# A change to a kernel

A Trainium2 kernel in raw Bass. Each change is traced through the code before it is run; then its result is given, and at the end why.

## The inputs

From the reference program:

~~~python
D_MODEL = 1024
BATCH = 1
SEQ = 256
DEPTH = 2
N_EVEN = (DEPTH + 1) // 2
N_ODD = DEPTH // 2
EPS = 1e-6
ROPE_THETA = 10000.0
D_FF = -(-(8 * D_MODEL) // (3 * 256)) * 256
CONV_WIDTH = D_MODEL // 2
POOL_WIDTH = D_MODEL - CONV_WIDTH
POOL_WINDOWS = (2, 4, 8, 16)
POOL_GROUP = POOL_WIDTH // len(POOL_WINDOWS)
SHORT_CONV_K = 3
EVEN_IN = 3 * CONV_WIDTH + POOL_WIDTH
HEAD_DIM = 64
NSA_WIDTH = D_MODEL // 2
NSA_HEADS = NSA_WIDTH // HEAD_DIM
NSA_KV_GROUPS = 2
GROUP_SIZE = NSA_HEADS // NSA_KV_GROUPS
KV_WIDTH = NSA_KV_GROUPS * HEAD_DIM
CMP_BLOCK = 32
CMP_STRIDE = 16
CMP_HIDDEN = 4 * HEAD_DIM
SEL_BLOCK = 64
N_SELECT = 8
WINDOW = 512
Q_BLOCK = 128
FORCE_SCORE = 1e4
NEG = -1e30
TINY = 1e-30
CONF_WIDTH = D_MODEL - NSA_WIDTH
CONF_K = 31
ODD_PARTS = (NSA_WIDTH, KV_WIDTH, KV_WIDTH, KV_WIDTH, KV_WIDTH, KV_WIDTH, KV_WIDTH,
             3 * NSA_HEADS, 2 * CONF_WIDTH)
ODD_IN = sum(ODD_PARTS)
DEPTH_2 = 1
W_BR = D_MODEL // 2
N_BRANCH = 3
MOBA_BLOCK = 256
def setup_inputs(seed=0):
    out = dict(first_inputs(seed))
    for name, value in second_inputs(seed + 1).items():
        if name != "x":
            out[name + "_2"] = value
    return out
def setup_inputs(seed=0):
    import zlib
    import numpy as np
    out = dict(_drawn_inputs(seed))
    spreads = {}
    factors = {'q_norm': 8.0,
     'k_norm': 8.0,
     'cmp_pos': 5.177,
     'conf_dw_b': 6.494,
     'conf_ln_g': 5.13,
     'conf_ln_b': 8.0,
     'ln_g_2': 8.0,
     'qk_g_2': 8.0,
     'sinks_2': 59.579,
     'rel_bias_2': 3.526}
    for name, (base, spread) in spreads.items():
        noise = np.random.default_rng([zlib.crc32(name.encode()), seed]).standard_normal(out[name].shape)
        drawn = base * np.exp(spread * noise) if base else spread * noise
        out[name] = jnp.asarray(drawn.astype(out[name].dtype))
    for name, factor in factors.items():
        out[name] = (out[name] * factor).astype(out[name].dtype)
    return out
~~~

## The kernel

This version passes the check below. Parts that the changes do not touch are left out, as marked.

~~~python
from contextlib import ExitStack
import numpy as np
import concourse.bass as bass
from concourse import mybir
F32 = mybir.dt.float32
F32R = mybir.dt.float32r
ALU = mybir.AluOpType
ACT = mybir.ActivationFunctionType
AX = mybir.AxisListType
P = 128
T = 256
NT = T // P
D = 1024
KC = D // P
FF = 2816
# ... lines 16 to 31 left out
FFC = 256
FSTEPS = FF // FFC
V_NORM_MIX, V_NORM_FFN, V_LN2, V_CONV_A, V_POOL_S, V_DWB, V_LNG, V_LNB, V_QK, V_POS = (
    0, 16, 32, 40, 52, 56, 60, 64, 68, 74)
V_ROWS = 106
# ... lines 37 to 89 left out
def build(nc, a, out):
    ctx = ExitStack()
    with ctx:
# ... lines 93 to 100 left out
        hhi = sb("hhi", [P, KC, T], F32R)
        hlo = sb("hlo", [P, KC, T], F32R)
        yhi = sb("yhi", [P, KC, T], F32R)
        ylo = sb("ylo", [P, KC, T], F32R)
# ... lines 105 to 112 left out
        ident = sb("ident", [P, P])
        vec = sb("vec", [P, V_ROWS])
# ... lines 115 to 119 left out
        sinv = sb("sinv", [P, NT])
# ... lines 121 to 128 left out
        ps = ctx.enter_context(nc.psum_tensor("ps", [P, 8, 512], F32))
# ... lines 130 to 147 left out
        xn = xsq[:, :, 0:D]
        sg = carve(2, 2, T)
        gu = carve(2, 2, T)
        ghi = yhi[:, 0:4, :].rearrange("p (b f) t -> p b f t", b=2)
        glo = ylo[:, 0:4, :].rearrange("p (b f) t -> p b f t", b=2)
# ... lines 153 to 175 left out
        th = carve(2, 2, T)
# ... lines 177 to 210 left out
        last = [early.at[0], carve.at[0]]
# ... lines 212 to 241 left out
        hi_ready, lo_ready, tile_used = sem("hi_ready"), sem("lo_ready"), sem("tile_used")
        x_landed, consts_landed = sem("x_landed"), sem("consts_landed")
        eps_set, zero_set = sem("eps_set"), sem("zero_set")
        vec_T, vec_ready = sem("vec_T"), sem("vec_ready")
        sq_sum, rms_inv = sem("sq_sum"), sem("rms_inv")
        xn1_ready, rows_done = sem("xn1_ready"), sem("rows_done")
        xn_ready, xn_T, h_hi, h_lo = sem("xn_ready"), sem("xn_T"), sem("h_hi"), sem("h_lo")
        x_added = sem("x_added")
# ... lines 250 to 252 left out
        y_hi, y_lo = sem("y_hi"), sem("y_lo")
# ... lines 254 to 266 left out
        silu_ready, gu_ready, gu_hi, gu_lo = sem("silu_ready"), sem("gu_ready"), sem("gu_hi"), sem("gu_lo")
# ... lines 268 to 274 left out
        th_ready, z_ready, conf_step, u_copied, u_squared, u_summed, u_mean, u_root = (
            sem("th_ready"), sem("z_ready"), sem("conf_step"), sem("u_copied"), sem("u_squared"),
# ... lines 277 to 293 left out
        fin_w, fin_v, fin_p, oacc_ready, oT_done, oT_hi, oT_lo = (
            sem("fin_w"), sem("fin_v"), sem("fin_p"), sem("oacc_ready"), sem("oT_done"), sem("oT_hi"),
            sem("oT_lo"))
# ... lines 297 to 300 left out
        N_MIX0 = 0
        N_FFN0 = N_MIX0 + len(mix0)
        N_MIX1 = N_FFN0 + 3 * FSTEPS
# ... lines 304 to 309 stand in the diff
            act.wait_ge(tile_landed[n0 % RAW], i * (16 * 6 // RAW) + 16 * (n0 // RAW + 1))
            if not isinstance(i, int) or n0 + 6 * i >= SPLIT:
                act.wait_ge(tile_used, i * 6 + (n0 - SPLIT + 1))
            nc.scalar.activation(whi[:, n0 % SPLIT, :], raw[:, n0 % RAW, :], ACT.Copy).then_inc(hi_ready, 1)
        def split_lo(dve, n0, i=0):
            if isinstance(i, int) and n0 + 6 * i >= total_tiles:
                return
            dve.wait_ge(hi_ready, i * 6 + (n0 + 1))
            nc.vector.tensor_tensor(wlo[:, n0 % SPLIT, :], raw[:, n0 % RAW, :],
                                    whi[:, n0 % SPLIT, :].bitcast(F32), ALU.subtract).then_inc(lo_ready, 1)
        def load_tile(sp, n0, src, i=0):
            if not isinstance(i, int) or n0 + 6 * i >= RAW:
                sp.wait_ge(lo_ready, i * 6 + (n0 - RAW + 1))
            sp.dma_start(raw[:, n0 % RAW, :].rearrange("p (k n) -> p k n", k=src.shape[1]),
                         src).then_inc(tile_landed[n0 % RAW], 16)
        def product(dst, l_hi, l_lo, r_hi, r_lo, first, last):
            nc.tensor.matmul(dst, l_hi, r_hi, start=first, stop=False)
            nc.tensor.matmul(dst, l_hi, r_lo, start=False, stop=False)
            return nc.tensor.matmul(dst, l_lo, r_hi, start=False, stop=last)
# ... lines 329 to 376 stand in the diff
                pool.wait_ge(sq_sum, NT * e + i + 1)
                nc.gpsimd.tensor_tensor(sinv[:, t], ssum[:, t], nhalf[:, 0:1], ALU.pow).then_inc(rms_inv, 1)
        def norm_dve(dve, e, v0):
            dve.wait_ge(rms_inv, NT * e + 1)
            nc.vector.tensor_scalar(xn[:, 0, :], x[:, 0, 0:D], sinv[:, 0:1], None, ALU.mult).then_inc(xn_ready, 1)
            if e == 0:
                dve.wait_ge(vec_T, 2)
                nc.vector.tensor_scalar(vec[:, 0:V_CONV_A], ps[:, 0, 0:V_CONV_A], float(D) ** 0.5, None,
                                        ALU.mult).then_inc(vec_ready, 1)
                nc.vector.tensor_copy(vec[:, V_CONV_A:], ps[:, 0, V_CONV_A:V_ROWS]).then_inc(vec_ready, 1)
                nc.vector.tensor_copy(dwv[:, :, :].rearrange("p k c -> p (k c)"),
# ... lines 388 to 416 stand in the diff
            return n + 3 * c + 4 if c < FSTEPS - 1 else n + 3 * c + 2
        def ffn_src(l, kind, c):
# ... lines 419 to 422 left out
        def steps_of(engine, step, tail):
            step(0, 0)
            step(1, 0)
            with engine.Fori(0, 4) as i:
                step(2, i)
                step(3, i)
            step(10, 0)
            tail()
        def ffn_sp(sp, l, n):
            def step(c, i):
# ... lines 433 to 436 left out
            steps_of(sp, step, lambda: load_tile(sp, n + 32, ffn_src(l, "d", FSTEPS - 1)))
        def ffn_act(act, l, n):
            def step(c, i):
                g, b = g_tile(n, c), 4 + 2 * (c % 2)
                split_hi(act, g + 2, i)
                act.wait_ge(tile_used, i * 6 + (g + 1))
                nc.scalar.activation(sg[:, c % 2, :, :].rearrange("p f t -> p (f t)"), ps[:, b, :],
# ... lines 444 to 453 stand in the diff
                split_lo(dve, g + 2, i)
                if c:
                    split_lo(dve, g + 3, i)
                dve.wait_ge(silu_ready, i * 2 + (FSTEPS * l + c + 1))
                dve.wait_ge(tile_used, i * 6 + (g + 2))
# ... lines 459 to 495 stand in the diff
            if n:
                pe.wait_ge(s_shifted, 2 * n)
            two = jobs[2 * p:2 * p + 2]
            for e, (qh, ql, kh, kl, bias, v, g, col) in enumerate(two):
                for part in range(3):
                    mm = nc.tensor.matmul(ps[:, e, 0:len(v) * P], ql if part == 2 else qh, kl if part == 1 else kh,
                                          start=(part == 0), stop=(part == 2))
# ... lines 503 to 560 left out
        def group_out(act, g, dst, src=lambda bank: bank):
# ... lines 562 to 589 left out
        TOK, CMP, OUT1 = N_MIX1 + 2, N_MIX1 + 9, N_MIX1 + 13
        CONF = ((N_MIX1, N_MIX1 + 1), (N_MIX1 + 7, N_MIX1 + 8))
# ... lines 592 to 594 left out
        LN_MEAN, LN_DEV, LN_SQ, LN_VAR, LN_ROOT, LN_NORM, LN_SILU, LN_LO = 24, 24, 25, 25, 26, 27, 28, 29
        GROUP_STEP = (8, 16, 24, 32)
# ... lines 597 to 605 stand in the diff
                    hi, lo = w_parts(n, 4)
                    for i in range(NT):
                        tok = slice(i * P, (i + 1) * P)
                        for k in range(4):
                            mm = product(ps[:, 4 + 2 * t + i, :], hhi[:, 4 * half + k, tok],
                                         hlo[:, 4 * half + k, tok], hi[:, k, :], lo[:, k, :],
                                         half == 0 and k == 0, half == 1 and k == 3)
                    mm.then_inc(tile_used, 1)
            n = TOK + 4
            pe.wait_ge(lo_ready, n + 1)
            pe.wait_ge(g_lo, 1)
            hi, lo = w_parts(n, KC)
            for i in range(NT):
                tok = slice(i * P, (i + 1) * P)
# ... lines 620 to 625 left out
            mm.then_inc(tile_used, 1)
            pe.wait_ge(kc_roped, 2)
            pe.wait_ge(kv_twice, 3)
            for i in range(NT):
                for c in range(4):
                    at = (c % 2) * T + i * P
                    mm = nc.tensor.transpose(ps[:, 6 + c // 2, at:at + P],
# ... lines 633 to 641 stand in the diff
                for c in range(4):
                    at = (c % 2) * T + i * P
                    mm = nc.tensor.transpose(ps[:, 4 + c // 2, at:at + P], hb[:, i, 4 + 2 * c:6 + 2 * c, :].rearrange("p e d -> p (e d)"),
                                             ident[:, :])
# ... lines 646 to 660 left out
            def out_rows(j, k0, first, last):
                n = OUT1 + j
                pe.wait_ge(lo_ready, n + 1)
                mm_rows(n, yhi, ylo, k0, first, last).then_inc(tile_used, 1)
# ... lines 665 to 673 left out
            for m in STEPS1:
                if m in CMP_STEP:
# ... lines 676 to 683 left out
                    hi, lo = w_parts(n, KC)
# ... lines 685 to 763 left out
                    channel_mean(dsq, 0)
                if m == ROWS_STEP:
# ... lines 766 to 774 stand in the diff
        def m1_loads(sp, late):
            sp.wait_ge(x_added, 4)
            if late:
                sp.wait_ge(xn_T, 12)
# ... lines 779 to 793 left out
            for dst, src in late_loads if late else early_loads:
                sp.dma_start(dst, src).then_inc(m1_late if late else m1_early, 16)
        def mix1_act(act):
            act.wait_ge(m1_early, 16 * 5)
# ... lines 798 to 805 stand in the diff
                    conf_tanh(0)
                if t == 3:
                    act.wait_ge(tile_used, TOK + 2)
# ... lines 809 to 811 left out
                if t == 5:
                    act.wait_ge(tile_used, TOK + 4)
                    for i in range(NT):
                        nc.scalar.activation(uk[:, i, 0:4, :, :].rearrange("p a g d -> p (a g d)"),
                                             ps[:, 6 + i, :], ACT.Copy).then_inc(u_copied, 1)
                if t == 6:
                    act.wait_ge(tile_used, TOK + 5)
# ... lines 819 to 821 left out
                    for i in range(NT):
# ... lines 823 to 825 left out
                        nc.scalar.activation(gth[:, i, :], ps[:, 2 + i, 256:280], ACT.Tanh,
                                             scale=0.5).then_inc(gate_tanh, 1)
# ... lines 828 to 851 left out
            for m in STEPS1:
# ... lines 853 to 868 left out
                if m - 2 in GELU_STEP:
                    kv = GELU_STEP.index(m - 2)
                    act.wait_ge(gelu_step, 5 * kv + 3)
                    nc.scalar.activation(hid[:, 3, :, :], hid[:, 3, :, :], ACT.Tanh,
                                         scale=0.7978845608028654).then_inc(gelu_tanh, 1)
# ... lines 874 to 911 left out
                if m == LN_SILU:
                    act.wait_ge(ln_norm, 1)
                    for c in range(CC):
                        nc.scalar.activation(dsq[:, c, :], zc[:, c, :], ACT.Silu,
                                             scale=vec[:, V_LNG + c:V_LNG + c + 1],
                                             bias=vec[:, V_LNB + c:V_LNB + c + 1]).then_inc(z_silu, 1)
                    act.wait_ge(z_silu, CC)
                    nc.scalar.activation(yhi[:, 4:8, :], dsq[:, :, :], ACT.Copy).then_inc(z_hi, 1)
# ... lines 920 to 926 stand in the diff
                                    ALU.subtract).then_inc(g_lo, 1)
            dve.wait_ge(zpad_set, 1)
            dve.wait_ge(half_set, 1)
            def conf_z(pair):
                dve.wait_ge(th_ready, pair + 1)
# ... lines 932 to 938 stand in the diff
                for _ in range(count):
                    s = conv_at[0]
                    if s >= last:
# ... lines 942 to 945 left out
                    if k == 0:
                        dve.wait_ge(z_ready, c + 1)
                        nc.vector.tensor_scalar(zc[:, c, :], src, w, vec[:, V_DWB + c:V_DWB + c + 1], ALU.mult,
                                                ALU.add).then_inc(conf_step, 1)
# ... lines 950 to 1082 left out
            for m in STEPS1:
# ... lines 1084 to 1143 left out
                if m == LN_LO:
                    dve.wait_ge(z_hi, 1)
                    nc.vector.tensor_tensor(ylo[:, 4:8, :], dsq[:, :, :], yhi[:, 4:8, :].bitcast(F32),
                                            ALU.subtract).then_inc(z_lo, 1)
# ... lines 1148 to 1154 stand in the diff
            def bc(ap, n, axis):
                return ap.unsqueeze(axis).broadcast_to([*ap.shape[:axis], n, *ap.shape[axis:]])
# ... lines 1157 to 1269 left out
        order, b2_tiles, uses, n_qk = [], [], 0, 0
# ... lines 1271 to 1273 left out
        for items, u in segments:
            body = []
            for kind, who, j, srcs in items:
                use0 = uses
# ... lines 1278 to 1309 left out
            if u is not None:
# ... lines 1311 to 1318 left out
                for k, e in enumerate(body):
                    mixed.append(e)
                    if e[0] == "weights":
# ... lines 1322 to 1324 left out
                        if u in BRANCH_END and done < len(steps) <= want:
                            mixed.append(("finish", BRANCH_END[u]))
# ... lines 1327 to 1332 stand in the diff
        order += [("merged", 2), ("merged", 3)]
        assert len(b2_tiles) == 51
        N_OUT2 = N_B2 + len(b2_tiles)
# ... lines 1336 to 1338 left out
        def bank(use):
            return 5 + use % 3
# ... lines 1341 to 1349 left out
                    counts[name] += 1
                    RELEASED.append((turned if name == "turned" else emptied, counts[name]))
# ... lines 1352 to 1362 stand in the diff
                    if kind in "qkvs" or kind == "kv":
                        kc = KC if kind == "kv" else 4
                        if t == 0:
                            wait_use(pe, use0 + part)
# ... lines 1367 to 1374 stand in the diff
                    elif kind == "G":
                        if part == 0:
                            wait_use(pe, use0)
                        hi, lo = w_parts(n, KC)
                        c = slice(part * P, part * P + P)
                        for k in range(KC):
                            mm = product(ps[:, bank(use0), part * T:(part + 1) * T], hi[:, k, c], lo[:, k, c],
                                         hhi[:, k, :], hlo[:, k, :], k == 0, k == KC - 1)
                    else:
                        if part == 0:
                            pe.wait_ge(br_lo, who + 1)
                        wait_use(pe, use0 + part)
                        hi, lo = w_parts(n, 4)
                        for f in range(2):
                            c = slice((2 * part + f) * P, (2 * part + f + 1) * P)
                            for k in range(4):
                                mm = product(ps[:, bank(use0 + part), f * T:(f + 1) * T], hi[:, k, c], lo[:, k, c],
                                             yhi[:, k, :], ylo[:, k, :], k == 0, k == 3)
                    if part == 1:
                        mm.then_inc(tile_used, 1)
                elif e[0] == "job":
                    _, u, m = e
                    if m == -1:
# ... lines 1398 to 1404 stand in the diff
                    raw_, width = (qraw, 4) if item[0] == "q" else (kraw, 4 if item[0] == "k" else 2)
                    pe.wait_ge(b_scaled, qk_index(item) * 2 + 2)
# ... lines 1407 to 1437 left out
        T_COUNT, at = {}, 0
# ... lines 1439 to 1457 left out
        def blk2_sp(sp):
# ... lines 1459 to 1467 left out
            for j, src in enumerate(b2_tiles):
                for u, hh in due.get(j, ()):
                    bias_load(sp, u, hh)
                load_tile(sp, N_B2 + j, src)
        def turn_part(t, item, b):
            return t[:, 0 if item[0] == "q" else 1, item[1] % 2, 2 * b:2 * b + 2, :].rearrange("p c t -> p (c t)")
        def turn_gain(item):
# ... lines 1475 to 1481 stand in the diff
                    split_hi(act, e[2] + 2)
                elif e[0] == "empty":
                    kind, who, j, use0, n0, count = e[1]
                    act.wait_ge(tile_used, n0 + count)
                    if kind in ("q", "k"):
                        dst = qraw if kind == "q" else kraw
                        if qk_index(e[1]) >= 2:
                            act.wait_ge(b_T, before_T(e[1]))
                        for i in range(NT):
                            nc.scalar.activation(dst[:, i, :], ps[:, bank(use0 + i), :], ACT.Copy).then_inc(emptied, 1)
# ... lines 1492 to 1507 left out
                    elif kind == "s":
                        for i in range(NT):
                            nc.scalar.activation(gth2[:, i, :], ps[:, bank(use0 + i), :], ACT.Tanh,
                                                 scale=0.5).then_inc(b_tanh, 1)
# ... lines 1512 to 1590 left out
        def blk2_dve(dve):
            dve.wait_ge(sink_landed, 16)
            nc.vector.tensor_scalar(nsink[:, 1, :], nsink[:, 0, :], -1.0, None, ALU.mult).then_inc(c_step, 1)
            for e in order:
# ... lines 1595 to 1605 left out
                elif e[0] == "gate":
                    kind, who, j, use0, n0, count = e[1]
# ... lines 1608 to 1611 left out
                elif e[0] == "merge":
                    kind, who, j, use0, n0, count = e[1]
# ... lines 1614 to 1628 left out
                elif e[0] == "turn":
                    _, item, use = e
                    for b in range(1 if item[0] == "kv" else 2):
                        hi, lo = turn_part(qkh, item, b), turn_part(qkl, item, b)
# ... lines 1633 to 1642 left out
                elif e[0] == "branch":
                    b = e[1]
                    dve.wait_ge(br_hi, b + 1)
                    nc.vector.tensor_tensor(ylo[:, 0:4, :], brT[:, :, :], yhi[:, 0:4, :].bitcast(F32),
                                            ALU.subtract).then_inc(br_lo, 1)
                elif e[0] == "merged":
                    r = e[1]
                    for k in range(2):
                        dve.wait_ge(m_hi, 2 * r + k + 1)
                        nc.vector.scalar_tensor_tensor(merged(ylo, hlo, r, k), macc[:, 2 * r + k, :], 0.5,
                                                       merged(yhi, hhi, r, k).bitcast(F32), ALU.mult,
# ... lines 1654 to 1660 stand in the diff
                nonlocal at
                at += 1
# ... lines 1663 to 1697 left out
        OUTPUTS = (((0, 5),), ((1, 2), (2, 3), (3, 4)), ((0, 5),))
        def scale_tile(engine, ops, b, i, scaled, at):
# ... lines 1700 to 1702 left out
            parts = [(o, comb[:, f]) for o, f in OUTPUTS[b]]
# ... lines 1704 to 1812 left out
        def _(act):
# ... lines 1814 to 1819 left out
            for t in range(8):
# ... lines 1821 to 1826 left out
                if t in (2, 5):
                    act.wait_ge(tile_used, N_MIX0 + t + 1)
                    j = t // 3
                    nc.scalar.activation(ctile[:, 2 * j:2 * j + 2, :].rearrange("p f t -> p (f t)"),
                                         ps[:, t, :], ACT.Copy).then_inc(c_copied, 1)
            act.wait_ge(half_set, 1)
            nc.scalar.activation(dwh[:, :], dwv[:, 0:PE_TAPS, 3], ACT.Copy).then_inc(dw_hi, 1)
            act.wait_ge(pool_mm, 1)
            for j in range(CC):
                nc.scalar.activation(yhi[:, CC + j, :], ps[:, j // 2, (j % 2) * T:(j % 2 + 1) * T], ACT.Copy,
                                     scale=vec[:, V_POOL_S + j:V_POOL_S + j + 1]).then_inc(y_hi, 1)
            split_hi(act, N_MIX0 + 10)
# ... lines 1839 to 1845 stand in the diff
            norm_act(act, 2, V_NORM_MIX + KC)
            mix1_act(act)
            norm_act(act, 3, V_NORM_FFN + KC)
            ffn_act(act, 1, N_FFN1)
# ... lines 1850 to 1852 left out
        def _(dve):
            norm_dve(dve, 0, V_NORM_MIX)
            split_lo(dve, 1)
            dve.wait_ge(vec_ready, 3)
            nc.vector.tensor_scalar(dwv[:, :, :], dwv[:, :, :], 0.5, None, ALU.mult).then_inc(half_set, 1)
            nc.vector.tensor_scalar(qk8[:, :], vec[:, V_QK:V_QK + 6], HD ** -0.5, None, ALU.mult).then_inc(half_set, 1)
            def pooling():
# ... lines 1860 to 1862 left out
                src, dst, lead = pool_b, pool_c, 1
                for g in range(1, 4):
# ... lines 1865 to 1869 left out
                    src, dst = dst, src
# ... lines 1871 to 1922 left out
            for j in range(CC):
                dve.wait_ge(y_hi, j // 2 * 2 + 2)
                nc.vector.scalar_tensor_tensor(ylo[:, CC + j, :], ps[:, j // 2, (j % 2) * T:(j % 2 + 1) * T],
                                               vec[:, V_POOL_S + j:V_POOL_S + j + 1],
                                               yhi[:, CC + j, :].bitcast(F32),
                                               ALU.mult, ALU.subtract).then_inc(y_lo, 1)
            split_lo(dve, N_MIX0 + 10)
            dve.wait_ge(dw_hi, 1)
            nc.vector.tensor_tensor(dwl[:, :], dwv[:, 0:PE_TAPS, 3], dwh[:, :].bitcast(F32),
                                    ALU.subtract).then_inc(dw_lo, 1)
            gate(1)
            for j in range(CC):
                dve.wait_ge(y_hi, CC + j + 1)
                nc.vector.tensor_tensor(ylo[:, j, :], yb[:, j, :], yhi[:, j, :].bitcast(F32),
# ... lines 1937 to 1943 stand in the diff
            mix1_dve(dve)
            norm_dve(dve, 3, V_NORM_FFN + KC)
            ffn_dve(dve, 1, N_FFN1)
# ... lines 1947 to 1949 left out
        def _(pe):
            pe.wait_ge(ident_landed, 16)
            pe.wait_ge(vec_landed, 16 * N_VECTORS)
# ... lines 1953 to 1962 stand in the diff
                        .then_inc(bias_T, 1)
# ... lines 1964 to 1970 left out
            for g in range(CC):
# ... lines 1972 to 1992 stand in the diff
        "pool_scale", "w_out_even", "w_in_odd", "q_norm", "k_norm", "cmp_pos", "cmp_w1", "cmp_w2", "conf_dw",
# ... lines 1994 to 2009 left out
~~~

## The check

Each version is built for the chip and then run in the instruction-level simulator with its race detector on. The run must end, and the outputs must be finite and agree with the reference within bounds. A version can fail by a data race, a semaphore race, a deadlock, NaN or inf, wrong values, a read of memory that it has not written, or a refusal by the build. The simulator fills memory that was never written with NaN and refuses most reads of bytes that still belong to an earlier tile.

## Change 1, to the kernel above

~~~diff
--- before.py
+++ after.py
@@ -304,6 +304,7 @@
         N_FFN1 = N_MIX1 + len(mix1)
         N_B2 = N_FFN1 + 3 * FSTEPS
         total_tiles = N_B2 + 55
+        STAGES = (N_MIX0, N_FFN0, N_MIX1, N_FFN1, N_B2)
         def split_hi(act, n0, i=0):
             if isinstance(i, int) and n0 + 6 * i >= total_tiles:
                 return
@@ -329,48 +330,102 @@
         def w_parts(n, k):
             s = n % SPLIT
             return (whi[:, s, :].rearrange("p (k n) -> p k n", k=k), wlo[:, s, :].rearrange("p (k n) -> p k n", k=k))
-        def wait_h(pe, e, k, bank=0):
-            pe.wait_ge(h_lo, KC * e + max(k + 1, 2 * (bank - 4) + 2))
-        def mm_feature(n, bank, norm=None):
+        def mm_feature(n, bank):
             nc.tensor.wait_ge(lo_ready, n + 1)
             hi, lo = w_parts(n, KC)
             for f in range(2):
                 for k in range(KC):
                     c = slice(f * P, f * P + P)
-                    if f == 0 and norm is not None:
-                        wait_h(nc.tensor, norm, k, bank)
                     mm = product(ps[:, bank, f * T:(f + 1) * T], hi[:, k, c], lo[:, k, c],
                                  hhi[:, k, :], hlo[:, k, :], k == 0, k == KC - 1)
             mm.then_inc(tile_used, 1)
+        def first_tile(pe, e, n, bank, i, late):
+            hi, lo = w_parts(n, KC)
+            tok, at = slice(i * P, i * P + P), KC * (NT * e + i)
+            pe.wait_ge(hi_ready, n + 1)
+            if not late:
+                pe.wait_ge(lo_ready, n + 1)
+            for f in range(2):
+                c, dst = slice(f * P, f * P + P), ps[:, bank, f * T + i * P:f * T + i * P + P]
+                for k in range(KC):
+                    pe.wait_ge(h_hi, at + k + 1)
+                    nc.tensor.matmul(dst, hi[:, k, c], hhi[:, k, tok], start=(i + f + k == 0), stop=False)
+                    if late:
+                        pe.wait_ge(h_lo, at + k + 1)
+                        nc.tensor.matmul(dst, hi[:, k, c], hlo[:, k, tok], start=False, stop=False)
+                    else:
+                        nc.tensor.matmul(dst, lo[:, k, c], hhi[:, k, tok], start=False, stop=False)
+            pe.wait_ge(lo_ready, n + 1)
+            for f in range(2):
+                c, dst = slice(f * P, f * P + P), ps[:, bank, f * T + i * P:f * T + i * P + P]
+                for k in range(KC):
+                    pe.wait_ge(h_lo, at + k + 1)
+                    if late:
+                        mm = nc.tensor.matmul(dst, lo[:, k, c], hhi[:, k, tok], start=False, stop=(i + f == 2 and k == KC - 1))
+                    else:
+                        mm = nc.tensor.matmul(dst, hi[:, k, c], hlo[:, k, tok], start=False, stop=(i + f == 2 and k == KC - 1))
+            if i == NT - 1:
+                mm.then_inc(tile_used, 1)
+        def first_tiles(pe, e, n, banks):
+            first_tile(pe, e, n, banks[0], 0, False)
+            if e:
+                norm_pe(pe, e, 1)
+            first_tile(pe, e, n + 1, banks[1], 0, True)
+            first_tile(pe, e, n, banks[0], 1, False)
+            first_tile(pe, e, n + 1, banks[1], 1, True)
+        def rows_part(n, lhs_hi, lhs_lo, k0, i, h, first, last, bank=0):
+            hi, lo = w_parts(n, 2)
+            tok, c = slice(i * P, i * P + P), slice(h * 512, h * 512 + 512)
+            for k in range(2):
+                mm = product(ps[:, (bank + 2 * i) % 4 + h, :], lhs_hi[:, k0 + k, tok], lhs_lo[:, k0 + k, tok],
+                             hi[:, k, c], lo[:, k, c], first and k == 0, last and k == 1)
+            if last and 2 * i + h < 3:
+                mm.then_inc(rows_done, 1)
+            return mm
         def mm_rows(n, lhs_hi, lhs_lo, k0, first, last, bank=0):
-            hi, lo = w_parts(n, 2)
             for i in range(NT):
                 for h in range(2):
-                    for k in range(2):
-                        tok, c = slice(i * P, i * P + P), slice(h * 512, h * 512 + 512)
-                        mm = product(ps[:, bank + 2 * i + h, :], lhs_hi[:, k0 + k, tok], lhs_lo[:, k0 + k, tok],
-                                     hi[:, k, c], lo[:, k, c], first and k == 0, last and k == 1)
-                    if last and 2 * i + h < 3:
-                        mm.then_inc(rows_done, 1)
+                    mm = rows_part(n, lhs_hi, lhs_lo, k0, i, h, first, last, bank)
             return mm
+        def last_half(pe, e, n, lhs_hi, lhs_lo, k0, next_hi, next_lo, next_k0, bank=0):
+            for h in range(2):
+                mm = rows_part(n, lhs_hi, lhs_lo, k0, 1, h, False, False, bank)
+            mm.then_inc(tile_used, 1)
+            rows_part(n + 1, next_hi, next_lo, next_k0, 1, 0, False, True, bank)
+            norm_pe(pe, e, 0)
+            rows_part(n + 1, next_hi, next_lo, next_k0, 1, 1, False, True, bank).then_inc(tile_used, 1)
+        NORM_BANK = ((4, 6), (2, 0), (0, 2), (0, 2), (0, 2))
         def norm_act(act, e, v0):
             act.wait_ge(x_landed, 16)
             act.wait_ge(eps_set, 2)
-            for i in range(NT):
+            def square(i):
                 if e:
                     act.wait_ge(x_added, 4 * e - 2 + 2 * i)
                 nc.scalar.activation(xsq[:, i, 0:D + 1], x[:, i, 0:D + 1], ACT.Square,
                                      accum_out=ssum[:, i:i + 1]).then_inc(sq_sum, 1)
-            if e == 0:
+            def lead(i):
+                for k in range(KC):
+                    act.wait_ge(xn_T, 4 * e + 2 * i + k // 4 + 1)
+                    if k == 0:
+                        act.wait_ge(vec_ready, 3)
+                    nc.scalar.activation(hhi[:, k, i * P:(i + 1) * P],
+                                         ps[:, NORM_BANK[e][i] + k // 4, k % 4 * P:(k % 4 + 1) * P], ACT.Copy,
+                                         scale=vec[:, v0 + k:v0 + k + 1]).then_inc(h_hi, 1)
+            def scale():
+                act.wait_ge(rms_inv, NT * e + 2)
+                nc.scalar.activation(xn[:, 1, :], x[:, 1, 0:D], ACT.Copy, scale=sinv[:, 1:2]).then_inc(xn1_ready, 1)
+            square(0)
+            if e:
+                split_hi(act, STAGES[e] + 1)
+                lead(0)
+                square(1)
+                scale()
+            else:
+                square(1)
+                scale()
                 split_hi(act, 0)
-            act.wait_ge(rms_inv, NT * e + 2)
-            nc.scalar.activation(xn[:, 1, :], x[:, 1, 0:D], ACT.Copy, scale=sinv[:, 1:2]).then_inc(xn1_ready, 1)
-            for k in range(KC):
-                act.wait_ge(xn_T, 4 * e + k // 2 + 1)
-                if k == 0:
-                    act.wait_ge(vec_ready, 3)
-                nc.scalar.activation(hhi[:, k, :], ps[:, 4 + k // 2, (k % 2) * T:(k % 2 + 1) * T], ACT.Copy,
-                                     scale=vec[:, v0 + k:v0 + k + 1]).then_inc(h_hi, 1)
+                lead(0)
+            lead(1)
         def norm_pool(pool, e):
             for i in range(NT):
                 t = slice(i, i + 1)
@@ -388,29 +443,36 @@
                                       ps[:, 1, 0:CONF_K * CC]).then_inc(vec_ready, 1)
                 split_lo(dve, 0)
             else:
-                split_lo(dve, (N_FFN0, N_MIX1, N_FFN1, N_B2)[e - 1] + 1)
+                add_x(dve, e - 1, 1, STAGES[e], 2 if e == 1 else 0)
+            def rest(i):
+                for k in range(KC):
+                    dve.wait_ge(h_hi, KC * (NT * e + i) + k // 4 * 4 + 4)
+                    nc.vector.scalar_tensor_tensor(hlo[:, k, i * P:(i + 1) * P],
+                                                   ps[:, NORM_BANK[e][i] + k // 4, k % 4 * P:(k % 4 + 1) * P],
+                                                   vec[:, v0 + k:v0 + k + 1],
+                                                   hhi[:, k, i * P:(i + 1) * P].bitcast(F32),
+                                                   ALU.mult, ALU.subtract).then_inc(h_lo, 1)
+            rest(0)
+            if e:
+                split_lo(dve, STAGES[e] + 1)
+            rest(1)
+        def norm_pe(pe, e, i):
+            pe.wait_ge((xn_ready, xn1_ready)[i], e + 1)
+            if e:
+                pe.wait_ge(x_added, 4 * e - 2 + 2 * i)
             for k in range(KC):
-                dve.wait_ge(h_hi, KC * e + k // 2 * 2 + 2)
-                nc.vector.scalar_tensor_tensor(hlo[:, k, :], ps[:, 4 + k // 2, (k % 2) * T:(k % 2 + 1) * T],
-                                               vec[:, v0 + k:v0 + k + 1], hhi[:, k, :].bitcast(F32),
-                                               ALU.mult, ALU.subtract).then_inc(h_lo, 1)
-        def norm_pe(pe, e):
-            for i in range(NT):
-                pe.wait_ge((xn_ready, xn1_ready)[i], e + 1)
-                for k in range(KC):
-                    c = (k % 2) * T + i * P
-                    mm = nc.tensor.transpose(ps[:, 4 + k // 2, c:c + P], xn[:, i, k * P:(k + 1) * P], ident[:, :])
-                    if i and k % 2:
-                        mm.then_inc(xn_T, 1)
-        def add_x(dve, e, last_tile, bank=0):
-            for j in range(4):
-                i, h = j // 2, j % 2
-                if j < 3:
-                    dve.wait_ge(rows_done, 3 * e + j + 1)
+                mm = nc.tensor.transpose(ps[:, NORM_BANK[e][i] + k // 4, k % 4 * P:(k % 4 + 1) * P],
+                                         xn[:, i, k * P:(k + 1) * P], ident[:, :])
+                if k % 4 == 3:
+                    mm.then_inc(xn_T, 1)
+        def add_x(dve, e, i, last_tile, bank=0):
+            for h in range(2):
+                if 2 * i + h < 3:
+                    dve.wait_ge(rows_done, 3 * e + 2 * i + h + 1)
                 else:
                     dve.wait_ge(tile_used, last_tile)
                 xs = x[:, i, h * 512:(h + 1) * 512]
-                nc.vector.tensor_tensor(xs, xs, ps[:, bank + j, :], ALU.add).then_inc(x_added, 1)
+                nc.vector.tensor_tensor(xs, xs, ps[:, (bank + 2 * i) % 4 + h, :], ALU.add).then_inc(x_added, 1)
         def g_tile(n, c):
             return n if c == 0 else n + 3 * c - 1
         def d_tile(n, c):
@@ -444,10 +506,11 @@
                                      ACT.Silu).then_inc(silu_ready, 1)
                 if c:
                     split_hi(act, g + 3, i)
-                split_hi(act, g + 3 + (1 if c else 0), i)
+                if c < FSTEPS - 1:
+                    split_hi(act, g + 3 + (1 if c else 0), i)
                 act.wait_ge(gu_ready, i * 2 + (FSTEPS * l + c + 1))
                 nc.scalar.activation(ghi[:, c % 2, :, :], gu[:, c % 2, :, :], ACT.Copy).then_inc(gu_hi, 1)
-            steps_of(act, step, lambda: split_hi(act, n + 34))
+            steps_of(act, step, lambda: split_hi(act, n + 33))
         def ffn_dve(dve, l, n):
             def step(c, i):
                 g, b = g_tile(n, c), 4 + 2 * (c % 2)
@@ -459,37 +522,46 @@
                 nc.vector.tensor_tensor(gu[:, c % 2, :, :].rearrange("p f t -> p (f t)"),
                                         sg[:, c % 2, :, :].rearrange("p f t -> p (f t)"),
                                         ps[:, b + 1, :], ALU.mult).then_inc(gu_ready, 1)
-                split_lo(dve, g + 3 + (1 if c else 0), i)
+                if c < FSTEPS - 1:
+                    split_lo(dve, g + 3 + (1 if c else 0), i)
                 dve.wait_ge(gu_hi, i * 2 + (FSTEPS * l + c + 1))
                 nc.vector.tensor_tensor(glo[:, c % 2, :, :], gu[:, c % 2, :, :],
                                         ghi[:, c % 2, :, :].bitcast(F32), ALU.subtract).then_inc(gu_lo, 1)
-            steps_of(dve, step, lambda: None)
-            add_x(dve, 2 * l + 1, n + 3 * FSTEPS)
+            steps_of(dve, step, lambda: split_lo(dve, n + 33))
+            add_x(dve, 2 * l + 1, 0, n + 3 * FSTEPS)
         def ffn_pe(pe, l, n):
             def down(c, i, first=False):
                 t = d_tile(n, c)
                 pe.wait_ge(lo_ready, i * 6 + (t + 1))
                 pe.wait_ge(gu_lo, i * 2 + (FSTEPS * l + c + 1))
-                mm = mm_rows(t, ghi[:, c % 2, :, :], glo[:, c % 2, :, :], 0, first, c == FSTEPS - 1)
-                mm.then_inc(tile_used, 1)
+                mm_rows(t, ghi[:, c % 2, :, :], glo[:, c % 2, :, :], 0, first, False).then_inc(tile_used, 1)
             def step(c, i):
                 g, b = g_tile(n, c), 4 + 2 * (c % 2)
                 if c >= 2:
                     pe.wait_ge(gu_ready, i * 2 + (FSTEPS * l + c - 1))
-                for t, bank in ((g, b), (g + 1, b + 1)):
+                if c == 0:
+                    first_tiles(pe, 2 * l + 1, n, (b, b + 1))
+                for t, bank in ((g, b), (g + 1, b + 1)) if c else ():
                     pe.wait_ge(lo_ready, i * 6 + (t + 1))
                     hi, lo = w_parts(t, KC)
                     for f in range(2):
                         for k in range(KC):
                             cs = slice(f * P, f * P + P)
-                            if c == 0 and t == g and f == 0:
-                                wait_h(pe, 2 * l + 1, k, bank)
                             mm = product(ps[:, bank, f * T:(f + 1) * T], hi[:, k, cs], lo[:, k, cs],
                                          hhi[:, k, :], hlo[:, k, :], k == 0, k == KC - 1)
                     mm.then_inc(tile_used, 1)
-                if c:
+                if c and c < FSTEPS - 1:
                     down(c - 1, i, c == 1)
-            steps_of(pe, step, lambda: down(FSTEPS - 1, 0))
+            def tail():
+                t, c = d_tile(n, FSTEPS - 2), FSTEPS - 2
+                parts = [(ghi[:, k % 2, :, :], glo[:, k % 2, :, :]) for k in (c, c + 1)]
+                for k in range(2):
+                    pe.wait_ge(lo_ready, t + k + 1)
+                    pe.wait_ge(gu_lo, FSTEPS * l + c + k + 1)
+                    for h in range(2):
+                        rows_part(t + k, *parts[k], 0, 0, h, False, k == 1)
+                last_half(pe, 2 * l + 2, t, *parts[0], 0, *parts[1], 0)
+            steps_of(pe, step, tail)
         O_BANK = 4
         def pair_s(pe, jobs, p0, p):
             n = p0 + p
@@ -597,9 +669,11 @@
         STEPS1, ROWS_STEP, SPLIT_STEP = range(-2, 36), 33, 15
         CONV3_STEP = range(1, 15)
         def mix1_pe(pe):
-            mm_feature(CONF[0][0], 0, 2)
-            mm_feature(CONF[0][1], 1)
+            first_tiles(pe, 2, CONF[0][0], (6, 7))
             for t in range(2):
+                if t == 1:
+                    pe.wait_ge(th_ready, 1)
+                    pe.wait_ge(z_ready, 2)
                 for half in range(2):
                     n = TOK + 2 * t + half
                     pe.wait_ge(lo_ready, n + 1)
@@ -633,9 +707,7 @@
                                              twice[:, i, c // 2, c % 2, :, :].rearrange("p c d -> p (c d)"),
                                              ident[:, :])
             mm.then_inc(kc_heads_T, 1)
-            pe.wait_ge(th_ready, 1)
             mm_feature(CONF[1][0], 0)
-            pe.wait_ge(z_ready, 2)
             mm_feature(CONF[1][1], 1)
             pe.wait_ge(u_scaled, 2)
             for i in range(NT):
@@ -766,9 +838,13 @@
                     pe.wait_ge(z_lo, 1)
                     out_rows(0, 4, True, False)
                     out_rows(1, 6, False, False)
+            pe.wait_ge(oT_lo, 1)
+            for j in range(2):
+                pe.wait_ge(lo_ready, OUT1 + 3 + j)
+                for h in range(2):
+                    rows_part(OUT1 + 2 + j, yhi, ylo, 2 * j, 0, h, False, j == 1)
             pe.wait_ge(oT_lo, 2)
-            out_rows(2, 0, False, False)
-            out_rows(3, 2, False, True)
+            last_half(pe, 3, OUT1 + 2, yhi, ylo, 0, yhi, ylo, 2)
         def flat_part(y, kv):
             return y[:, 2 * kv:2 * kv + 2, :].rearrange("p a t -> p (a t)")[:, 0:16 * 2 * N_CMP]\
                 .rearrange("p (j n) -> p j n", j=16)
@@ -798,8 +874,8 @@
             nc.scalar.activation(gwhi[:, :, :], gwr[:, :, :], ACT.Copy).then_inc(g_hi, 1)
             def conf_tanh(pair):
                 act.wait_ge(tile_used, CONF[pair][0] + 1)
-                nc.scalar.activation(th[:, pair, :, :].rearrange("p f t -> p (f t)"), ps[:, 0, :], ACT.Tanh,
-                                     scale=0.5).then_inc(th_ready, 1)
+                nc.scalar.activation(th[:, pair, :, :].rearrange("p f t -> p (f t)"), ps[:, (6, 0)[pair], :],
+                                     ACT.Tanh, scale=0.5).then_inc(th_ready, 1)
             for t in range(9):
                 split_hi(act, N_MIX1 + t + 2)
                 if t == 0:
@@ -920,7 +996,6 @@
                 if m == ROWS_STEP:
                     split_hi(act, OUT1 + 3)
             split_hi(act, OUT1 + 4)
-            split_hi(act, OUT1 + 5)
         def mix1_dve(dve):
             dve.wait_ge(g_hi, 1)
             nc.vector.tensor_tensor(gwlo[:, :, :], gwr[:, :, :], gwhi[:, :, :].bitcast(F32),
@@ -932,7 +1007,7 @@
                 dve.wait_ge(tile_used, CONF[pair][1] + 1)
                 for f in range(2):
                     nc.vector.scalar_tensor_tensor(zp[:, 2 * pair + f, CONF_K - 1:], th[:, pair, f, :], 1.0,
-                                                   ps[:, 1, f * T:(f + 1) * T], ALU.add, ALU.mult)\
+                                                   ps[:, (7, 1)[pair], f * T:(f + 1) * T], ALU.add, ALU.mult)\
                         .then_inc(z_ready, 1)
             conv_at = [0]
             def conf_taps(count, last=2 * CONF_K):
@@ -1148,7 +1223,7 @@
                 if m == ROWS_STEP + 1:
                     split_lo(dve, OUT1 + 3)
             split_lo(dve, OUT1 + 4)
-            add_x(dve, 2, N_FFN1)
+            add_x(dve, 2, 0, N_FFN1)
         def mix1_pool(pool):
             pool.wait_ge(x_added, 8)
             nc.gpsimd.memset(zp[:, :, 0:CONF_K - 1], 0.0).then_inc(zpad_set, 1)
@@ -1327,6 +1402,8 @@
                         done = max(done, min(want, len(steps)))
                 assert done == len(steps)
                 body = mixed
+            if not order:
+                body[1], body[2] = body[2], body[1]
             order += body
         for p in pending:
             order += p[1]
@@ -1352,11 +1429,36 @@
         def wait_use(pe, use):
             if use >= 3:
                 pe.wait_ge(*RELEASED[use - 3])
+        def first_tokens(pe, n, i, b):
+            hi, lo = w_parts(n, 4)
+            t, tok = n - N_B2, slice(i * P, i * P + P)
+            at = KC * (NT * 4 + i) + 4 * t
+            pe.wait_ge(hi_ready, n + 1)
+            for k in range(4):
+                pe.wait_ge(h_hi, at + k + 1)
+                nc.tensor.matmul(ps[:, b, :], hhi[:, 4 * t + k, tok], hi[:, k, :], start=(t == 0 and k == 0), stop=False)
+                if t == 0:
+                    pe.wait_ge(lo_ready, n + 1)
+                    nc.tensor.matmul(ps[:, b, :], hhi[:, 4 * t + k, tok], lo[:, k, :], start=False, stop=False)
+                else:
+                    pe.wait_ge(h_lo, at + k + 1)
+                    nc.tensor.matmul(ps[:, b, :], hlo[:, 4 * t + k, tok], hi[:, k, :], start=False, stop=False)
+            for k in range(4):
+                if t == 0:
+                    pe.wait_ge(h_lo, at + k + 1)
+                    mm = nc.tensor.matmul(ps[:, b, :], hlo[:, 4 * t + k, tok], hi[:, k, :], start=False, stop=False)
+                else:
+                    pe.wait_ge(lo_ready, n + 1)
+                    mm = nc.tensor.matmul(ps[:, b, :], hhi[:, 4 * t + k, tok], lo[:, k, :], start=False, stop=(k == 3))
+            if i == NT - 1:
+                mm.then_inc(tile_used, 1)
         def blk2_pe(pe):
-            pe.wait_ge(x_added, 16)
-            norm_pe(pe, 4)
             for e in order:
-                if e[0] == "weights":
+                if e[0] == "weights" and e[2] < N_B2 + 2:
+                    first_tokens(pe, e[2], e[4], bank(e[1][3] + e[4]))
+                    if (e[2], e[4]) == (N_B2, 0):
+                        norm_pe(pe, 4, 1)
+                elif e[0] == "weights":
                     _, (kind, who, j, use0, n0, count), n, t, part = e
                     if part == 0:
                         pe.wait_ge(lo_ready, n + 1)
@@ -1367,8 +1469,6 @@
                         hi, lo = w_parts(n, kc)
                         tok = slice(part * P, part * P + P)
                         for k in range(kc):
-                            if n in (N_B2, N_B2 + 1):
-                                wait_h(pe, 4, 4 * t + k, bank(use0 + part))
                             mm = product(ps[:, bank(use0 + part), 0:TILE // kc], hhi[:, 4 * t + k, tok],
                                          hlo[:, 4 * t + k, tok], hi[:, k, :], lo[:, k, :],
                                          t == 0 and k == 0, t == count - 1 and k == kc - 1)
@@ -1398,7 +1498,7 @@
                         for use in unit_uses(u):
                             pe.wait_ge(*RELEASED[use])
                         if u == 0:
-                            pe.wait_ge(h_lo, 5 * KC)
+                            pe.wait_ge(h_lo, 5 * NT * KC)
                     pe_step(pe, units[u], PAIR0 + 8 * u, m)
                 elif e[0] == "turn":
                     _, item, use = e
@@ -1475,7 +1575,7 @@
             row = G_ROW[item[1]]
             return qk8[:, row[0]:row[0] + 1] if item[0] == "q" else vec[:, V_QK + row[1]:V_QK + row[1] + 1]
         def blk2_act(act):
-            act.wait_ge(h_lo, 5 * KC)
+            act.wait_ge(h_lo, 5 * NT * KC)
             act.dma_start(nsink[:, 0, :], a["sinks_2"][0].partition_broadcast(P)).then_inc(sink_landed, 16)
             for e in order:
                 if e[0] == "weights" and e[4] == 0:
@@ -1654,7 +1754,8 @@
                                                        ALU.subtract).then_inc(m_lo, 1)
                     if r >= 2:
                         split_lo(dve, N_OUT2 + r)
-            add_x(dve, 4, N_OUT2 + 4)
+            add_x(dve, 4, 0, N_OUT2 + 4)
+            add_x(dve, 4, 1, N_OUT2 + 4)
         def finish2(dve, b):
             at = {0: 1, 1: 2, 2: 10}[b]
             def step(ins):
@@ -1839,7 +1940,7 @@
             for j in range(CC):
                 act.wait_ge(yc_ready, j + 1)
                 nc.scalar.activation(yhi[:, j, :], yb[:, j, :], ACT.Copy).then_inc(y_hi, 1)
-            for t in range(11, 14):
+            for t in range(11, 13):
                 split_hi(act, N_MIX0 + t)
             norm_act(act, 1, V_NORM_FFN)
             ffn_act(act, 0, N_FFN0)
@@ -1937,7 +2038,7 @@
                                         ALU.subtract).then_inc(y_lo, 1)
             for t in range(11, 13):
                 split_lo(dve, N_MIX0 + t)
-            add_x(dve, 0, N_FFN0, 2)
+            add_x(dve, 0, 0, N_FFN0, 2)
             norm_dve(dve, 1, V_NORM_FFN)
             ffn_dve(dve, 0, N_FFN0)
             norm_dve(dve, 2, V_NORM_MIX + KC)
@@ -1953,10 +2054,13 @@
             nc.tensor.transpose(ps[:, 0, 0:V_ROWS], vrow[:, :], ident[0:V_ROWS, 0:V_ROWS]).then_inc(vec_T, 1)
             n2 = CONF_K * CC
             nc.tensor.transpose(ps[:, 1, 0:n2], vrow2[:, :], ident[0:n2, 0:n2]).then_inc(vec_T, 1)
-            norm_pe(pe, 0)
+            norm_pe(pe, 0, 0)
+            norm_pe(pe, 0, 1)
             pe.wait_ge(vec_ready, 3)
-            for t in range(8):
-                mm_feature(N_MIX0 + t, t, 0 if t == 0 else None)
+            first_tiles(pe, 0, N_MIX0, (0, 1))
+            for t in range(1, 8):
+                if t >= 2:
+                    mm_feature(N_MIX0 + t, t)
                 if t == 1:
                     pe.wait_ge(bias_loaded, 48)
                     nc.tensor.transpose(ps[0:N_BUCKETS, 6, 0:H_TOT], relb, ident[0:H_TOT, 0:H_TOT])\
@@ -1972,21 +2076,21 @@
                 mm = nc.tensor.matmul(ps[:, g // 2, (g % 2) * T:(g % 2 + 1) * T], pw[:, g, :],
                                       (pool_b, pool_c)[g % 2][:, g, 16:], start=True, stop=True)
             mm.then_inc(pool_mm, 1)
-            for j in range(4):
+            for j in range(2):
                 pe.wait_ge(lo_ready, N_MIX0 + 8 + j + 1)
-                pe.wait_ge(y_lo, (2 * j + 2) if j < 2 else (8 if j == 3 else 6))
+                pe.wait_ge(y_lo, 2 * j + 2)
                 if j == 0:
                     pe.wait_ge(yc_ready, 2)
                     pe.wait_ge(c_copied, 2)
-                mm_rows(N_MIX0 + 8 + j, yhi, ylo, (4, 6, 0, 2)[j], j == 0, j == 3, 2).then_inc(tile_used, 1)
-            pe.wait_ge(x_added, 4)
-            norm_pe(pe, 1)
+                mm_rows(N_MIX0 + 8 + j, yhi, ylo, 4 + 2 * j, j == 0, False, 2).then_inc(tile_used, 1)
+            for j in range(2):
+                pe.wait_ge(lo_ready, N_MIX0 + 10 + j + 1)
+                pe.wait_ge(y_lo, 2 * j + 6)
+                for h in range(2):
+                    rows_part(N_MIX0 + 10 + j, yhi, ylo, 2 * j, 0, h, False, j == 1, 2)
+            last_half(pe, 1, N_MIX0 + 10, yhi, ylo, 0, yhi, ylo, 2, 2)
             ffn_pe(pe, 0, N_FFN0)
-            pe.wait_ge(x_added, 8)
-            norm_pe(pe, 2)
             mix1_pe(pe)
-            pe.wait_ge(x_added, 12)
-            norm_pe(pe, 3)
             ffn_pe(pe, 1, N_FFN1)
             blk2_pe(pe)
 _INS = ["x", "norm_mix", "norm_ffn", "ffn_gate", "ffn_up", "ffn_down", "w_in_even", "conv_a", "pool_w",
~~~

### Trace

1. The diff, in order.
 - STAGES holds the first tile of each stage.
 - `wait_h` goes. `first_tile`/`first_tiles` work per token half, waiting on `h_hi`, `h_lo`, `hi_ready` and `lo_ready`.
 - `rows_part`/`mm_rows` move the row banks from `bank + 2*i + h` to `(bank + 2*i) % 4 + h`. `last_half` interleaves `norm_pe(e, 0)`.
 - NORM_BANK moves the transposes. `norm_act`, `norm_dve` and `norm_pe` run per half; `add_x` takes i.
 - FFN act/dve/pe: the split of tile n+33 moves to the tail, and the last two down tiles go by halves.
 - Mix1: the first conf pair goes to banks 6 and 7; `th_ready`/`z_ready` waits move; the output ends in `last_half`; one split goes.
 - Block 2: body[1] and body[2] swap, `first_tokens` is new, and `h_lo` becomes 5*NT*KC.
 - Block 0: splits 11 to 12, `add_x(dve, 0, 0, N_FFN0, 2)`, `norm_pe` twice, `first_tiles` into banks 0 and 1, and the output rows with bank=2.

2. First stage, e=0. The transposes use NORM_BANK[0]=(4,6): half 0 in banks 4 and 5, half 1 in 6 and 7. `h_hi` and `h_lo` run 1 to 8 for half 0 and 9 to 16 for half 1. Can a later feature tile overwrite banks 4 to 7 before DVE reads them? `first_tile(pe, e, n + 1, banks[1], 1, True)` has at=8 and ends with `pe.wait_ge(h_lo, at + k + 1)` up to 16. That is all of half 1, so the bias transpose into bank 6 and tiles 4 to 7 come later. This closes.

3. Accumulate flags in `first_tile`. Only i=f=k=0 has start. The Trainium skill (PSUM — Partial Sum Buffer) states that a first matmul clears the bits of the whole 2 KiB bank in the quadrants written, and that a later matmul overwrites where the bit is clear. The f=1 columns 256..383 and the i=1 columns 128..255 and 384..511 begin with clear bits, so they overwrite first and add afterwards. Each half adds hi*hhi, lo*hhi and hi*hlo once. Values hold.

4. Split accounting at the end of block 0. Eight input tiles plus four output tiles give N_FFN0=12. ACT splits 11 and 12, and `norm_act(1)` splits `STAGES[1] + 1` = 13. DVE splits 11 and 12, then 13 after `rest(0)`. Orders agree. Inside the FFN, c=10 now skips its last split; the tail does n+33 and the next norm does STAGES+1 = n+34. Nothing is skipped or doubled.

5. Could `last_half` for e=1 deadlock? PE finishes rows i=0 (`rows_done` 1 and 2), DVE adds (`x_added` 2), ACT squares half 0, Pool gives `rms_inv` 3, and DVE writes xn[0] (`xn_ready` 2). PE's `norm_pe(1, 0)` waits for `xn_ready` 2 and `x_added` 2, both reached without anything PE has yet to issue. It then issues the last rows and `tile_used` 12, which lets DVE's `add_x(…, 1, 12, 2)` give `x_added` 4. ACT's square(1) waits for 4 and its scale for `rms_inv` 4. No cycle.

6. Banks around that norm. Rows with bank=2: i=0 gives 2 and 3; i=1 gives (2+2)%4=0, so 0 and 1. `norm_pe(1, 0)` writes 2 and 3 after `x_added` 2, and `norm_pe(1, 1)` writes 0 and 1 after `x_added` 4. Those pairs are ordered. But the old rows used banks 2 to 5, so 0 and 1 are new destinations. What did they hold before?

7. Before the rows PE runs, for g in 0..3, `nc.tensor.matmul(ps[:, g // 2, (g % 2) * T:(g % 2 + 1) * T], pw[:, g, :], …)` and gives `pool_mm`. So bank 0 holds pool groups 0 and 1, and bank 1 holds groups 2 and 3. ACT reads `ps[:, j // 2, …]` into yhi[:, CC + j], giving `y_hi` 1 to 4. DVE reads the same columns in `scalar_tensor_tensor(ylo[:, CC + j, :], ps[:, j // 2, …`, giving `y_lo` 1 to 4. DVE's groups 2 and 3 wait for `y_hi` 4.

8. The next PE lines: for j=0, `pe.wait_ge(lo_ready, N_MIX0 + 8 + j + 1)`, `pe.wait_ge(y_lo, 2 * j + 2)` = 2, `yc_ready` 2, `c_copied` 2, then `mm_rows(…, 4, True, False, 2)`. With first=True it writes in order bank 2, bank 3, bank 0 (i=1, h=0), bank 1 (i=1, h=1), the first matmul in each with start set. No wait lies between these.
 - Bank 0: `y_lo` 2 covers DVE's reads of groups 0 and 1, and their ACT reads came before through `y_hi` 2. Ordered.
 - Bank 1: DVE's reads of groups 2 and 3 are `y_lo` 3 and 4. ACT's reads are `y_hi` 3 and 4, which `y_lo` 2 does not imply either.

9. Does another wait at j=0 imply `y_lo` 4?
 - `lo_ready` N_MIX0+9 is the split of tile 8. DVE's split of tile 10 stands directly after the y_lo loop and splits go in tile order. Nothing between the loop and that split is a split, so tiles 8 and 9 precede the loop. No cover.
 - `yc_ready` 2: ACT consumes four counts, and `gate(1)` stands after the pool loop. The body of gate is left out, but with two counts each, `gate(0)` gives the first two before the loop. No cover.
 - `c_copied` 2 comes from ACT's copies at t=2 and t=5, before `pool_mm` is awaited. No cover.
 - The wait for `y_lo` 4 is at j=1, after all four bank writes of j=0.
 In the old code these banks were never touched by the rows, which is why `y_lo` 2 was enough there.

10. So PE's start matmul into bank 1 is unordered against ACT's and DVE's reads of pool groups 2 and 3. The Trainium skill's PSUM page says the chip does not arbitrate two engines on one bank and quadrant but raises a collision, and that a synchronisation must separate them. PE has about eighteen matmuls to issue first (banks 2, 3 and 0), so in time the reads may be over, but no semaphore says so.

11. Remaining places, briefly. Mix1's first pair in 6 and 7 is read by ACT (`th_ready` 1) and DVE (`z_ready` 2); PE waits for both before t=1 writes banks 6 and 7. Block 2: `first_tokens` halves wait on at=64+… up to 80, matching `5 * NT * KC` = 80. FFN tail: `tile_used` rises for both down tiles inside `last_half`. At e=1 `norm_pe(…, 1)` writes banks 0 and 1, away from banks 4 and 5.

12. Weighing: the missing order at bank 1 holds on every schedule as a lack of an edge, and it lies in the first block, before the new code in later stages. The arithmetic and the split counts look right, so no deadlock or wrong sum is expected before it. The one reservation is the body of gate, which is left out. The forecast is a race report between PE's row product into PSUM bank 1 and the pool readout of groups 2 and 3.

Verdict before the run: it fails with a data race (chance of passing: 10 in 100).

### Result

The version failed with a data race.

~~~text
PsumBankConflict: PSUM bank conflict (core 0): PE WRITE(ps) and the earlier DVE READ(ps) both use PSUM bank 1, partitions 0-31, and nothing orders them: the earlier instruction is DVE instruction #62 and engine PE is only synchronized with DVE instructions through #60.
Prior Instruction I-2177 : DVE TensorScalarPtr wait:S[y_hi]>=4 out=[dt.float32r@ylo_sb_set+1792:[[2048, 128], [1, 256]]] in=[dt.float32@ps_set+768:[[4096, 128], [1, 256]], dt.float32@vec_sb_set+55:[[106, 128], [1, 1]], dt.float32@yhi_sb_set+1792:[[2048, 128], [1, 256]]] op0=AluOpType.mult reverse0=False op1=AluOpType.subtract reverse1=False apply_transpose=False is_tensor_scalar_addr=False is_scalar_tensor_tensor=True is_tensor_tensor_scan=False negate_second_output=False  update:S[y_lo]++1
Current Instruction I-4404 :  PE Matmult out=[dt.float32@ps_set+512:[[4096, 128], [1, 512]]] in=[dt.float32r@whi_sb_set+4608:[[6144, 128], [1, 512]], dt.float32r@yhi_sb_set+1152:[[2048, 128], [1, 128]]] start_tensor_calc=True stop_tensor_calc=False tile_size=(128, 128) tile_position=(0, 0) 
~~~

## Trying a fix

Steps 8 to 10 found this fault: the write at `ps_set+512` is the j=0 product with i=1, h=1. DVE #62 reads `ps_set+768` and gives `y_lo` 4, while PE's wait for 2 reaches #60. The j=0 rows need `y_lo` 4, which also covers ACT's reads through `y_hi` 4.

~~~diff
--- before.py
+++ after.py
@@ -2079,5 +2079,5 @@
             for j in range(2):
                 pe.wait_ge(lo_ready, N_MIX0 + 8 + j + 1)
-                pe.wait_ge(y_lo, 2 * j + 2)
+                pe.wait_ge(y_lo, 4)
                 if j == 0:
                     pe.wait_ge(yc_ready, 2)
~~~

All four pool readouts now precede the first row product, so banks 0 and 1 are free of DVE and ACT reads. The four counts need only `pool_mm` and ACT's four copies, both ahead of the rows, so no cycle arises, and later `y_lo` increments follow on the same engine. The remaining risk is a fault that this one hid in later stages, such as the halves under `oT_lo` 1 or the place of `conf_z(0)`, which rest on left-out lines. A pass is likelier. Chance of passing: 77 in 100.

The patched version passed the check.

The run confirms that this wait closes the race; the patched version was not run on a chip. The patch cures the fault but adds more order than needed. "The j=0 rows need `y_lo` 4" is too broad: only the bank 1 write needs it. Bank 0 and token half 0 now also wait for the readouts of groups 2 and 3; by the code shown, a wait before half 1 would serve. "need only `pool_mm` and ACT's four copies" omits DVE's earlier instructions, partly left out.

## Why change 1 failed

The rule comes from the message: two engines on one bank and the same partitions need an order. The Trainium skill's PSUM page says the chip does not arbitrate and that colliding reads mostly return wrong data, so a chip would be exposed whenever timing overlaps (not run). Before the change these rows used banks 2 to 5, out of reach of the pool readout, so, as to that readout, a wait for the operands was enough.

The trace in hindsight. The forecast was right, and by the true cause. Steps 7 to 9 decided it, and they hold. The message confirms the DVE half of the pair in step 10. The ACT reads that the step also names are not in the message; they are likely unordered too, since `y_lo` 2 implies only `y_hi` 2.



In step 9 the `yc_ready` argument rests on the left-out body of `gate`; the message settles that doubt, as PE's order with DVE fell short of the last readout. The pass of the patched version supports steps 2 to 5 and 11, in the simulator only.

To carry over. When a change moves matmul output to other PSUM banks, list for each new bank the last reads and writes by other engines in the quadrants written, and check that the waits before the first write there order all of them, directly or through another engine, and do not merely cover the operands.
